# A change to a kernel

A Trainium2 kernel in Tile. Each change is traced through the code before it is run; then its result is given, and at the end why.

## The inputs

From the reference program:

~~~python
D_MODEL = 1024
BATCH = 1
SEQ = 512
DEPTH = 2
DEC_BATCH = 8
DEC_SEQ = 16
PAST_LEN = 512
CHUNK = 64
HEAD_DIM = 64
EPS = 1e-6
A_HEADS = 8
A_WIDTH = A_HEADS * HEAD_DIM
SB_BLOCK = 128
B_HEADS = 4
B_DK = 64
B_DV = 128
B_KW = B_HEADS * B_DK
B_VW = B_HEADS * B_DV
B_GATE_RANK = 16
B_GATE_TEMP = 16.0
GLA_CHUNK = 64
C_HEADS = 16
C_WIDTH = C_HEADS * HEAD_DIM
C_LEFT_CHUNKS = 8
C_WINDOW = C_LEFT_CHUNKS * CHUNK
REL_MIN = -(CHUNK - 1)
REL_MAX = 128
N_REL = REL_MAX - REL_MIN + 1
D_FF = -(-8 * D_MODEL // (3 * 256)) * 256
N_AB = (DEPTH + 1) // 2
N_C = DEPTH // 2
AB_IN = 3 * A_WIDTH + 2 * B_KW + B_VW + B_GATE_RANK + B_VW
AB_OUT = A_WIDTH + B_VW
kernel_name = "hybrid_stickbreak_gla_chunkband_stream_step"
_first_inputs = setup_inputs
_narrow_inputs = setup_inputs
~~~

The reference program's inputs, by name, type and shape:

~~~text
x_prompt: float32 [1, 512, 1024]
x_sample: float32 [8, 16, 1024]
cache_a_k: float32 [1, 8, 512, 8, 64]
cache_a_v: float32 [1, 8, 512, 8, 64]
state_b: float32 [1, 8, 4, 64, 128]
cache_c_k: float32 [1, 8, 512, 16, 64]
cache_c_v: float32 [1, 8, 512, 16, 64]
norm_mix_g: float32 [2, 1024]
norm_ffn_g: float32 [2, 1024]
w_in_ab: float32 [1, 1024, 3088]
w_gate_b: float32 [1, 16, 256]
b_gate_b: float32 [1, 256]
norm_gla_g: float32 [1, 512]
w_out_ab: float32 [1, 1024, 1024]
w_qkv_c: float32 [1, 1024, 3072]
rel_bias_c: float32 [1, 16, 192]
w_out_c: float32 [1, 1024, 1024]
w_ffn_gate: float32 [2, 1024, 2816]
w_ffn_up: float32 [2, 1024, 2816]
w_ffn_down: float32 [2, 2816, 1024]
norm_final_g: float32 [1024]
~~~

## The kernel

This version passes the check below. Parts that the changes do not touch are left out, as marked.

~~~python
from contextlib import ExitStack, contextmanager, nullcontext
import concourse.bass as bass
import concourse.tile as tile
from concourse import mybir
from concourse.masks import make_identity
from concourse._compat import with_exitstack
F32 = mybir.dt.float32
F32R = mybir.dt.float32r
BF16 = mybir.dt.bfloat16
I32 = mybir.dt.int32
AF = mybir.ActivationFunctionType
ALU = mybir.AluOpType
PSUM = bass.MemoryType.PSUM
P = 128
D = 1024
NB = 5
NT = NB * P
SEQ = 512
DB = 8
DS = 16
# ... lines 21 to 30 left out
NKR = 4
NKT = 2
NVR = 5
NWS = 6
# ... lines 35 to 47 stand in the diff
@with_exitstack
def kernel_body(
    ctx: ExitStack,
    tc: tile.TileContext,
    x_prompt, x_sample, cache_a_k, cache_a_v, state_b, cache_c_k, cache_c_v,
    norm_mix_g, norm_ffn_g, w_in_ab, w_gate_b, b_gate_b, norm_gla_g, w_out_ab,
    w_qkv_c, rel_ext, w_out_c, w_ffn_gate, w_ffn_up, w_ffn_down, norm_final_g,
    y_prompt, y_sample, a_k_prompt, a_v_prompt, a_k_sample, a_v_sample,
    b_state_prompt, b_state_sample, c_k_prompt, c_v_prompt, c_k_sample, c_v_sample,
):
    nc = tc.nc
    const = ctx.enter_context(tc.tile_pool(name="const", bufs=1))
    pool = ctx.enter_context(tc.tile_pool(name="pool", bufs=1))
    small = ctx.enter_context(tc.tile_pool(name="small", bufs=4))
    pps = ctx.enter_context(tc.tile_pool(name="pps", bufs=3, space=PSUM))
# ... lines 63 to 81 stand in the diff
            return pools[where].tile(shape, dt, tag=tag, bufs=bufs, name=name)
        return f
    t5 = tagged("t5", N5)
    kr_ = tagged("kr", NKR, "stage")
    kt_ = tagged("kt", NKT, "stage")
# ... lines 87 to 93 stand in the diff
    znew_ = tagged("znew", 2, "stage")
    kf_ = tagged("kf", 2, "stage")
    gt_ = tagged("gt", NGT, "stage")
    u2_ = tagged("u2", 5, "stage")
# ... lines 98 to 105 stand in the diff
    base = [0]
    @contextmanager
    def priority(p):
        old = tc.cur_priority
        if old >= 0:
            base[0] = old
        tc.cur_priority = p
        yield
        tc.cur_priority = old
    @contextmanager
    def plain():
        old = tc.cur_priority
        tc.cur_priority = base[0]
        yield
        tc.cur_priority = old
# ... lines 121 to 135 left out
    def load_g(i):
        src = (norm_mix_g, norm_ffn_g)[i % 2][i // 2]
# ... lines 138 to 174 left out
    xs_flat = x_sample.rearrange("b t d -> (b t) d")
    def x_rows(src_p, src_s, b):
        return src_p[0, b * P:(b + 1) * P, :] if b < 4 else src_s
    last_exp = []
    def rstd_of(xt, sb=None):
        ss = small.tile([P, 2], F32, tag="ss", name="ss")
        for i in range(2):
            j = (sb or ws)([P, 512], "sqj")
            nc.scalar.activation(j, xt[i], AF.Square, scale=1.0 / 32.0, accum_out=ss[:, i:i + 1])
# ... lines 184 to 186 left out
        V = nc.vector
        V.tensor_scalar(v, ss[:, 0:1], ss[:, 1:2], EPS, op0=ALU.add, op1=ALU.add)
        nc.scalar.activation(r, v, AF.Ln)
        last_exp[:] = [nc.scalar.activation(r, r, AF.Exp, scale=-0.5)]
# ... lines 191 to 200 stand in the diff
                nc.tensor.transpose(tp[:, j, :], h[:, j * P:(j + 1) * P], ident)
            for j in range(4):
                c = 4 * i + j
                if len(hT) == 4:
                    d = hT[c // 2][:, c % 2, b * P:(b + 1) * P]
                    if j % 2:
                        nc.vector.tensor_scalar(d, tp[:, j, :], gm[:, gi, c:c + 1], None, op0=ALU.mult)
                    else:
                        nc.scalar.activation(d, tp[:, j, :], AF.Copy, scale=gm[:, gi, c:c + 1])
                    continue
                H = hT[c][:, 0, b * P:(b + 1) * P]
                L = hT[c][:, 1, b * P:(b + 1) * P]
                g = gm[:, gi, c:c + 1]
                nc.scalar.activation(H, tp[:, j, :], AF.Copy, scale=g)
                nc.vector.scalar_tensor_tensor(
                    L, tp[:, j, :], g, H.bitcast(F32), op0=ALU.mult, op1=ALU.subtract)
# ... lines 217 to 220 left out
    def load_raw(src, kc, n, name="raw"):
        raw = pool.tile([P, kc, n], F32, tag="raw", bufs=NRAW, name=name)
        nc.sync.dma_start(raw, src.rearrange("(k p) n -> p k n", p=P))
        return raw
    def split(rawv, kc, n):
        H = pool.tile([P, kc, n], F32R, tag="wh", bufs=NHL, name="wh")
        L = pool.tile([P, kc, n], F32R, tag="wl", bufs=NHL, name="wl")
        nc.scalar.copy(H, rawv)
        nc.vector.tensor_sub(L, rawv, H.bitcast(F32))
        return H, L
    def proj_ws(W, c0, hT, evac, n=P):
        raw = load_raw(W[:, c0:c0 + n], 8, n)
        ps = []
        HL = [split(raw[:, 4 * q:4 * q + 4, :], 4, n) for q in range(2)]
        def half(i):
            s = slice(320 * i, 320 * i + 320)
            ps.append(pp([n, 320], f"pw{i}"))
            for k in range(8):
                H, L = HL[k // 4]
                MM(ps[i], lhsT=H[:, k % 4, :], rhs=hT[k][:, 0, s], start=(k == 0), stop=False)
                MM(ps[i], lhsT=H[:, k % 4, :], rhs=hT[k][:, 1, s], start=False, stop=False)
                MM(ps[i], lhsT=L[:, k % 4, :], rhs=hT[k][:, 0, s], start=False, stop=(k == 7))
        half(0)
        half(1)
# ... lines 245 to 251 stand in the diff
            bs = slice(b * P, (b + 1) * P)
            H, L = HL[k]
            MM(ps[b], lhsT=lhs[k][:, 0, bs], rhs=H, start=(k == 0), stop=False)
            MM(ps[b], lhsT=lhs[k][:, 0, bs], rhs=L, start=False, stop=False)
            MM(ps[b], lhsT=lhs[k][:, 1, bs], rhs=H, start=False, stop=(k == K - 1))
        for k0 in range(0, K, kr):
            m = min(kr, K - k0)
            raw = load_raw(W[k0 * P:(k0 + m) * P, c0:c0 + n], m, n)
            for k in range(k0, k0 + m):
                H, L = split(raw[:, k - k0:k - k0 + 1, :], 1, n)
# ... lines 262 to 269 left out
    def proj_as2(W, c0, n, hT, evac, by_block=False, early=False):
        ps = [pp([P, 2, 256], "pm") for _ in range(3)]
        HL = []
        def mms(b, q):
            bs = slice(b * P, (b + 1) * P)
            d = ps[b // 2][:, b % 2, :n]
            H, L = HL[q]
# ... lines 277 to 283 left out
        for k0 in (0, 4):
            with priority(2 * FIRST + 1000) if early else nullcontext():
                raw = load_raw(W[k0 * P:(k0 + 4) * P, c0:c0 + n], 4, n)
# ... lines 287 to 296 left out
    def evac_q(dst, bd):
        def f(ps):
            n1 = SEQ - 320
            for s, src in ((slice(0, 320), ps[0]), (slice(320, SEQ), ps[1][:, :n1])):
                H = dst[:, 0, s]
# ... lines 302 to 309 left out
    def evac_k(dst, kfd, kout_p, kout_s, hp):
        def f(ps):
            n1 = SEQ - 320
            kf = kf_([P, SEQ], "kf")
            for s, src in ((slice(0, 320), ps[0]), (slice(320, SEQ), ps[1][:, :n1])):
                nc.scalar.copy(kf[:, s], src)
            nc.scalar.copy(kfd, ps[1][:, n1:])
            nc.scalar.copy(dst[:, 0, :], kf)
# ... lines 318 to 328 stand in the diff
            nc.gpsimd.dma_start(
                kout_p.rearrange("(b p) h d -> p b (h d)", p=P)[:, :, cs], kn[:, :4, :])
            nc.gpsimd.dma_start(
                kout_s.rearrange("b t h d -> (b t) (h d)")[:, cs], kn[:, 4, :])
        return f
    def stick_break(n, z, out):
        l = ws([P, n], "l")
        nc.scalar.activation(l, z, AF.Abs)
        nc.scalar.activation(l, l, AF.Exp, scale=-1.0)
        nc.scalar.activation(l, l, AF.Ln, bias=1.0)
        nc.vector.scalar_tensor_tensor(l, z, 0.0, l, op0=ALU.max, op1=ALU.add)
        nc.vector.tensor_tensor_scan(l[:, ::-1], l[:, ::-1], l[:, ::-1], 0.0,
                                     op0=ALU.add, op1=ALU.bypass)
        out = l if out is None else out
        nc.vector.tensor_sub(out, z, l)
        nc.scalar.activation(out, out, AF.Exp)
        return out
    def softmax(n, z, out, bias):
# ... lines 347 to 351 left out
        nc.vector.tensor_scalar(m, m, -1.0, None, op0=ALU.mult)
        nc.scalar.activation(s, s, AF.Exp, bias=m, accum_out=tot)
        nc.vector.reciprocal(tot, tot)
        nc.vector.tensor_scalar(s, s, tot, None, op0=ALU.mult)
        return s
    def attend_prompt(qT, kT, v, c0, odst, weights, mask):
# ... lines 358 to 364 stand in the diff
                    MM(zs[h][:, :n], lhsT=qT[r, i, bs], rhs=kT[r, j, :n], start=(i + j == 0),
                       stop=(i == 1 and not mask))
            if mask:
                for z in zs:
                    MM(z[:, bs], lhsT=identb, rhs=mask_a, start=False, stop=True)
# ... lines 370 to 376 stand in the diff
                tv = t[:, :n].rearrange("p (j t) -> p j t", t=P)
                if h == 0:
                    nc.scalar.copy(wT, tv)
                else:
# ... lines 381 to 387 stand in the diff
                       rhs=wTs[h][:, j, :], start=(j == 0), stop=(j == b))
            nc.vector.tensor_copy(odst[:, bs], o)
    def new_key_scores(qbd, kfs, mask):
        zp = zb([P, DB, DS], "znp")
        for b in range(DB):
            for p in range(4):
                MM(zp[32 * p:32 * p + 32, b, :], lhsT=qbd[:, p, b].rearrange("p h t -> p (h t)"),
                   rhs=kfs[:, p, b * DS:(b + 1) * DS], start=True, stop=True, tile_position=(0, 32 * p))
        zn = znew_([P, DB, DS], "zn")
        if mask is None:
            nc.vector.tensor_copy(zn, zp)
# ... lines 399 to 416 stand in the diff
            if j % 2:
                nc.vector.tensor_copy(kt, tp)
            else:
                nc.scalar.copy(kt, tp)
            for p in range(4):
                MM(z[32 * p:32 * p + 32, j * P:(j + 1) * P], lhsT=qbd[:, p, b].rearrange("p h t -> p (h t)"),
                   rhs=kt[:, p, :], start=True, stop=True, tile_position=(0, 32 * p))
        zs = ws([P, 528], "zsb")
# ... lines 425 to 431 stand in the diff
        wT = ws([P, 4, P], "wTs")
        wT4 = w5([P, P], "wT4")
        for j in range(4):
            nc.tensor.transpose(z[:, j * P:(j + 1) * P], w[:, j * P:(j + 1) * P], ident)
        nc.scalar.copy(wT, z.rearrange("p (j t) -> p j t", t=P))
        nc.tensor.transpose(z[:, 0:P], wn.rearrange("p b t -> p (b t)"), ident)
        nc.scalar.copy(wT4, z[:, 0:P])
        o = z[:, P:2 * P]
        for j in range(NB):
            vj = vr[:, j, :] if j < 4 else vnew
            wj = wT[:, j, :] if j < 4 else wT4
            for p in range(4):
                MM(o[32 * p:32 * p + 32, :], lhsT=wj[:, 32 * p:32 * p + 32], rhs=vj[:, p * P:(p + 1) * P],
                   start=(j == 0), stop=(j == NB - 1), tile_position=(0, 32 * p))
        osb = w5([P, P], "osb")
        nc.vector.tensor_copy(osb, o)
        nc.tensor.transpose(z[:, 2 * P:3 * P], osb, ident)
        ot = z[:, 2 * P:3 * P].rearrange("p (a h t) -> p a h t", a=4, h=2)
        for h in range(2):
# ... lines 451 to 563 stand in the diff
            return t
        st = {}
        def copy(ps):
            t = u2_([P, 320], "u2")
            nc.scalar.copy(t, ps)
            return t
# ... lines 570 to 582 stand in the diff
            s2 = weights(s1, A[0][0], ALU.subtract)
            product(Z, s2, "t2", False)
            q7 = copy(Q)
            st["U"] = copy(Z)
            Y = pp([P, 320], "py")
            s4 = weights(A[0][1], s2, ALU.subtract)
            product(Y, s4, "b22")
            product(Z, s1, "t1", False)
            out(0, 1, Z, copy(Y))
            out(1, 1, Z, q7)
# ... lines 593 to 610 stand in the diff
                            silu.append(nc.scalar.activation(sg[m], sg[m], AF.Silu))
                def out_u(m, n, a, b, sg=sg, gt=gt, up=[None, None]):
                    if up[m] is None:
                        up[m] = ws([P, 2, 320], "up")
                    nc.vector.tensor_add(up[m][:, n, :], a, b)
                    g = gt[m].rearrange("p i (n t) -> p i n t", n=2)
                    s = sg[m][:, n, :]
                    nc.vector.tensor_mul(s, s, up[m][:, n, :])
                    nc.scalar.copy(g[:, 0, n, :], s)
# ... lines 620 to 631 stand in the diff
            if gi == len(GROUPS) - 1:
                with tc.issue_after(silu[-1].ins):
                    nc.scalar.preload_act_table_set(LOGSET)
            for half in range(2):
                last = half == 1 and gi == len(GROUPS) - 1
                def ev(b, ps):
                    nc.vector.tensor_add(xt[b][half], xt[b][half], ps)
                    if last:
                        after(b)
                proj_as(l, w_ffn_down[l][c0 * P:(c0 + G) * P, :], 512 * half, 512, gT, ev,
# ... lines 642 to 655 stand in the diff
    W = w_in = w_in_ab[0]
    vt4 = v4([P, D], "vt4")
    va = vp([P, 4, 512], "va")
    vb = vp([P, 4, 512], "vb")
    kfs = kfs_([P, 4, P], "kfsa")
    qbd = t5([P, 4, DB, 2, DS], "qbda")
    nc.gpsimd.memset(qbd, 0.0)
    oT = [None] * 4
    oS = t5([P, 8, P], "oSa")
# ... lines 665 to 676 left out
    def values(W, c0, vt, v4s, out_p, out_s, cs, first=False):
        for u in range(2):
            us = slice(256 * u, 256 * u + 256)
# ... lines 680 to 683 left out
            proj_as2(W, c0 + 256 * u, 256, hT, ev, by_block=first and u == 0, early=first and u == 0 and W is w_in)
        if out_p is None:
            return
        nc.gpsimd.dma_start(out_p[0, 0].rearrange("(b p) h d -> p b (h d)", p=P)[:, :, cs], vt)
        nc.gpsimd.dma_start(out_s[0].rearrange("b t h d -> (b t) (h d)")[:, cs], v4s)
    msn = const.tile([P, DS], F32, name="msn")
    tp = zb([P, DS], "msnp")
    sel = w5([DS, 8, DS], "sel")
    nc.vector.tensor_copy(sel, ident[:DS, :DS].unsqueeze(1).to_broadcast([DS, 8, DS]))
    mk = w5([DS, DS], "mk")
# ... lines 694 to 706 stand in the diff
        def ev(ps):
            for q in range(2):
                nc.scalar.copy(glrT[:, 320 * q:320 * q + 320], ps[q])
        proj_ws(W, 2560, hT, ev, DS)
        with priority(2 * FIRST):
            for pr in range(2):
                for s in (slice(0, SEQ), slice(SEQ, NT)):
                    up = zb([P, s.stop - s.start], "up")
                    MM(up, lhsT=wgate[:, pr * P:(pr + 1) * P], rhs=glrT[:, s], start=True, stop=True)
# ... lines 716 to 744 left out
    def b_mix(pr, X0):
# ... lines 746 to 773 left out
        tp = zb([P, 4, P], "kdtp")
# ... lines 775 to 777 left out
        tp = zb([P, P], "kdtp2")
# ... lines 779 to 785 left out
        for c in range(8):
            b, o = c // 2, 64 * (c % 2)
            for h in range(2):
                MM(kv[c % 2][64 * h:64 * h + 64, b, :], lhsT=kdn[o:o + 64, b, 64 * h:64 * h + 64],
                   rhs=head_v(vb, h)[o:o + 64, b, :], start=True, stop=True)
        for c in range(8):
            nc.vector.scalar_tensor_tensor(
                S[:, c + 1, :], S[:, c, :], ebl[:, c:c + 1], kv[c % 2][:, c // 2, :],
                op0=ALU.mult, op1=ALU.add)
        nc.gpsimd.dma_start(
            b_state_prompt[0, 0, 2 * pr:2 * pr + 2].rearrange("h k v -> (h k) v"), S[:, 8, :])
        s0v = state_b[0, :, 2 * pr:2 * pr + 2].rearrange("b h k v -> (h k) b v")
        snv = b_state_sample[0, :, 2 * pr:2 * pr + 2].rearrange("b h k v -> (h k) b v")
        S0 = []
        for g in range(2):
            S0.append(kt_([P, 4, P], "S0"))
            with plain():
                nc.sync.dma_start(S0[g], s0v[:, 4 * g:4 * g + 4, :])
            Sn = kr_([P, 4, P], "Sn")
            kdm = kr_([P, 4, P], "kdm")
            nc.vector.tensor_tensor(
                kdm, kdn4.unsqueeze(1).to_broadcast([P, 4, P]),
                rowm[:, 4 * g:4 * g + 4].unsqueeze(2).to_broadcast([P, 4, P]), op=ALU.mult)
            kv = zb([P, 4, P], "kvs")
            for c in range(4):
                for h in range(2):
                    MM(kv[64 * h:64 * h + 64, c, :], lhsT=kdm[:, c, 64 * h:64 * h + 64],
                       rhs=head_v(vt4[:, 512:], h), start=True, stop=True)
            for c in range(4):
                nc.vector.scalar_tensor_tensor(
                    Sn[:, c, :], S0[g][:, c, :], ebl[:, 8 + 4 * g + c:9 + 4 * g + c], kv[:, c, :],
                    op0=ALU.mult, op1=ALU.add)
            nc.gpsimd.dma_start(snv[:, 4 * g:4 * g + 4, :], Sn)
        for h in range(2):
# ... lines 820 to 823 left out
            for b in range(4):
                bs = slice(b * P, (b + 1) * P)
# ... lines 826 to 831 left out
            for b in range(4):
                MM(og[:, b * P:(b + 1) * P], lhsT=head_v(vb, h)[:, b, :], rhs=am[:, b, :],
                   start=True, stop=False)
                for c in range(2):
                    cs = slice(b * P + 64 * c, b * P + 64 * c + 64)
# ... lines 837 to 865 left out
    def step(t):
        k, i = t[0], int(t[1])
        if k == "P":
            a_attend(i, *a_pair(i))
        elif k == "V":
            if i == 0:
                values(W, 1024, va, vt4[:, :512], a_v_prompt, a_v_sample, slice(0, 512), True)
            else:
                values(W, 2048, vb, vt4[:, 512:], None, None, None)
        elif k == "G":
            X1s.extend(b_gates())
        elif k == "K":
            X0[i] = b_qk(i)
        elif k == "M":
            oT[2 + i] = t5([P, 2, SEQ], f"oT{2 + i}")
            with priority(FIRST + MPRI + 10000 * i):
                b_mix(i, X0[i])
        elif k == "R":
            b_r(i)
    X1s = []
# ... lines 886 to 893 stand in the diff
        if not hT2:
            hT2.extend(new_hT("hTc"))
        for i in range(2):
            nc.gpsimd.dma_start(xd[b][:, 512 * i:512 * i + 512], xt[b][i])
        norm_block(xt[b], 2, hT2, b)
    stack.close()
# ... lines 900 to 906 stand in the diff
    qbd = [t5([P, 4, DB, 2, DS], "qbdc") for _ in range(2)]
    for q in qbd:
        nc.gpsimd.memset(q, 0.0)
    kfs = [kfs_([P, 4, P], "kfsc") for _ in range(2)]
    oT = [t5([P, 2, SEQ], f"oTc{i}") for i in range(4)]
    oS = t5([P, 8, P], "oSc")
    relw = rel_ext.shape[1]
    def c_pair(p):
        qT = qk([P, 2, SEQ], "qTc", F32R)
        kT = qk([P, 2, SEQ], "kTc", F32R)
        proj_ws(W, p * P, hT, evac_q(qT, qbd[p // 4][:, p % 4]))
        proj_ws(W, D + p * P, hT, evac_k(kT, kfs[p // 4][:, p % 4, :], c_k_prompt[0, 0], c_k_sample[0], p))
        return qT, kT
    def c_attend(p, qT, kT):
        with priority(FIRST + 200000 + 10000 * p):
            bt = t5([P, 2, SEQ], "bias")
            for h in range(2):
                nc.sync.dma_start(
                    bt[:, h, :], bass.AP(tensor=rel_ext.tensor, offset=(2 * p + h) * relw,
                                         ap=[[1, P], [1, SEQ]]))
            nc.gpsimd.memset(bt[:64, :, :64], NEG)
            attend_prompt(qT, kT, vc[p // 4], (p % 4) * P, oT[p // 2][:, p % 2, :],
                          lambda h, n, z: softmax(n, z, None, bt[:, h, :n][:, ::-1]), False)
# ... lines 930 to 951 stand in the diff
            c_values(half)
        pair = c_pair(p0)
# ... lines 954 to 967 stand in the diff
        y = t5([P, D], "y")
        for i in range(2):
            s = slice(512 * i, 512 * i + 512)
            nc.vector.scalar_tensor_tensor(y[:, s], xt[b][i], r, gf[:, s], op0=ALU.mult, op1=ALU.mult)
# ... lines 972 to 977 stand in the diff
        'w_qkv_c', 'rel_bias_c', 'w_out_c', 'w_ffn_gate', 'w_ffn_up', 'w_ffn_down', 'norm_final_g']
_OUTS = [
    ((1, 512, 1024), 'float32'), ((8, 16, 1024), 'float32'),
# ... lines 981 to 986 left out
def kernel(**inputs):
# ... lines 988 to 994 left out
    for name in _INS:
# ... lines 996 to 999 left out
        args.append(nc.dram_tensor(f"in_{name}_dram", a.shape, _mybir.dt.from_np(a.dtype), kind="ExternalInput").ap())
    for i, (shape, dtype) in enumerate(_OUTS):
        dt = _mybir.dt.from_np(_np.dtype(dtype))
        args.append(nc.dram_tensor(f"out_{i}_dram", shape, dt, kind="ExternalOutput").ap())
# ... lines 1004 to 1007 left out
~~~

## The check

Each version is built for the chip and then run in the instruction-level simulator with its race detector on. The run must end, and the outputs must be finite and agree with the reference within bounds. A version can fail by a data race, a semaphore race, a deadlock, NaN or inf, wrong values, a read of memory that it has not written, or a refusal by the build. The simulator fills memory that was never written with NaN and refuses most reads of bytes that still belong to an earlier tile. Tile gives a tile its slot at its first write; tiles of one tag take their slots in the order in which the code first writes them, while other ready work may be reordered; a deadlock over slots is found when the kernel is built.

## Change 1, to the kernel above

~~~diff
--- before.py
+++ after.py
@@ -35,13 +35,12 @@
 NW5 = 6
 NQK = 4
 NRAW = 2
-NGT = 6
+NGT = 9
 NHL = 4
 TAIL = 4
 ORDER = "V0 P0 G0 P1 K0 V1 M0 P2 K1 R0 M1 R2 P3 R1 R3"
+BANKS = ((1, 2), (2, 1))
 MPRI = 50000
-WHEN = ((20, 20, 20, 20), (4, 8, 12, 15))
-BANKS = (2, 3)
 GROUPS = (6, 6, 6, 4)
 FIRST = -1000000
 LOGSET = "natural_log_exp_and_others"
@@ -63,19 +62,20 @@
     banks = {}
     pools = {"all": pool}
     @contextmanager
-    def mixer_pools(na, nb):
+    def mixer_pools(nt, nb):
         with tc.tile_pool(name="mix", bufs=1, reuse_waits="tile") as m:
             pools["stage"] = m
-            with tc.tile_pool(name="pza", bufs=na, space=PSUM, reuse_waits="tile") as a:
-                with tc.tile_pool(name="pzb", bufs=nb, space=PSUM, reuse_waits="tile") as b:
-                    banks.update(za=a, zb=b)
-                    yield
+            with tc.tile_pool(name="pzz", bufs=1, space=PSUM, reuse_waits="tile") as a:
+                with tc.tile_pool(name="pzt", bufs=nt, space=PSUM, reuse_waits="tile") as t:
+                    with tc.tile_pool(name="pzb", bufs=nb, space=PSUM, reuse_waits="tile") as b:
+                        banks.update(zz=a, zt=t, zb=b)
+                        yield
     @contextmanager
     def ffn_pools():
         with tc.tile_pool(name="ffn", bufs=1, reuse_waits="tile") as m:
             pools["stage"] = m
             with tc.tile_pool(name="pf", bufs=5, space=PSUM, reuse_waits="tile") as a:
-                banks.update(za=a, zb=a)
+                banks.update(zt=a, zb=a)
                 yield
     def tagged(tag, bufs, where="all"):
         def f(shape, name, dt=F32):
@@ -87,7 +87,7 @@
     vr_ = tagged("vr", NVR, "stage")
     ws = tagged("ws", NWS)
     w5 = tagged("w5", NW5, "stage")
-    qk = tagged("qk", NQK)
+    qk = tagged("qk", NQK, "stage")
     vp = tagged("vp", 2, "stage")
     v4 = tagged("v4", 1, "stage")
     kfs_ = tagged("kfs", 2, "stage")
@@ -98,8 +98,11 @@
     sm_ = tagged("sm", 4, "stage")
     def pp(shape, name="pp"):
         return pps.tile(shape, F32, tag="pp", name=name)
-    def za(shape, name="za"):
-        return banks["za"].tile(shape, F32, tag="za", name=name)
+    def zz(name="zz"):
+        t = banks["zz"].tile([P, 2, 512], F32, tag="zz", name=name)
+        return [t[:, 0, :], t[:, 1, :]]
+    def zt(shape, name="zt"):
+        return banks["zt"].tile(shape, F32, tag="zb" if banks["zt"] is banks["zb"] else "zt", name=name)
     def zb(shape, name="zb"):
         return banks["zb"].tile(shape, F32, tag="zb", name=name)
     MM = nc.tensor.matmul
@@ -191,10 +194,10 @@
         V.tensor_scalar(a, r, r, v, op0=ALU.mult, op1=ALU.mult)
         V.tensor_scalar(r, a, -3.0, r, op0=ALU.add, op1=ALU.mult)
         return r
-    def norm_block(xt, gi, hT, b, sb=None, bank=None):
+    def norm_block(xt, gi, hT, b, sb=None):
         r = rstd_of(xt, sb)
         for i in range(2):
-            tp = (bank or za)([P, 4, P], "tp")
+            tp = (zt, zb)[i]([P, 4, P], "tp")
             h = (sb or ws)([P, 512], "h")
             (nc.vector, nc.gpsimd)[i].tensor_scalar(h, xt[i], r, -0.5, op0=ALU.mult, op1=ALU.mult)
             for j in range(4):
@@ -245,7 +248,7 @@
         evac(ps)
     def proj_as(l, W, c0, n, lhs, evac, tail=1):
         K = len(lhs)
-        ps = [pp([P, n], "pn") for _ in range(3)] + [za([P, n], "pn") for _ in range(2)]
+        ps = [pp([P, n], "pn") for _ in range(3)] + [zb([P, n], "pn") for _ in range(2)]
         HL = []
         kr = 2 if n > 340 else 3
         def mms(b, k):
@@ -318,11 +321,11 @@
             nc.vector.tensor_sub(dst[:, 1, :], kf, dst[:, 0, :].bitcast(F32))
             kn = kf_([P, NB, P], "kn")
             with priority(2 * FIRST):
-                tp = zb([P, 4, P], "ktp")
+                tp = zt([P, 4, P], "ktp")
                 for b in range(4):
                     nc.tensor.transpose(tp[:, b, :], kf[:, b * P:(b + 1) * P], ident)
                 nc.vector.tensor_copy(kn[:, :4, :], tp)
-                tp2 = zb([P, P], "ktp2")
+                tp2 = zt([P, P], "ktp2")
                 nc.tensor.transpose(tp2, kfd, ident)
                 nc.vector.tensor_copy(kn[:, 4, :], tp2)
             cs = slice(hp * P, (hp + 1) * P)
@@ -358,7 +361,7 @@
         for b in range(4):
             n = (b + 1) * P
             bs = slice(b * P, n)
-            zs = [za([P, 512], "z") for _ in range(2)]
+            zs = zz("z")
             for i, j in ((0, 0), (0, 1), (1, 0)):
                 for h in range(2):
                     r = slice(64 * h, 64 * h + 64)
@@ -370,7 +373,7 @@
             ws_ = [weights(h, n, zs[h][:, :n]) for h in range(2)]
             wTs, ts = [], []
             for h, w in enumerate(ws_):
-                t = zb([P, 512], "wtp")
+                t = zt([P, 512], "wtp")
                 wT = vr_([P, b + 1, P], "wT")
                 for j in range(b + 1):
                     nc.tensor.transpose(t[:, j * P:(j + 1) * P], w[:, j * P:(j + 1) * P], ident)
@@ -381,7 +384,7 @@
                     nc.vector.tensor_copy(wT, tv)
                 wTs.append(wT)
                 ts.append(t)
-            o = ts[0][:, :P]
+            o = ts[1][:, :P]
             for j in range(b + 1):
                 for h in range(2):
                     MM(o[64 * h:64 * h + 64, :], lhsT=v[:, j, c0 + 64 * h:c0 + 64 * h + 64],
@@ -399,18 +402,17 @@
         else:
             nc.vector.tensor_tensor(zn, zp, mask.unsqueeze(1).to_broadcast([P, DB, DS]), op=ALU.add)
         return zn
-    def attend_sample(ck, cv, b, cs, qbd, zn, vnew, weights, oS):
+    def attend_sample(ck, cv, b, cs, qbd, zn, vnew, weights, oS, z, kttp):
         def rows(src):
             return src[0, b].rearrange("(j p) h d -> p j (h d)", p=P)[:, :, cs]
         vr = vp([P, 4, 512], "vr")
         with plain():
             nc.sync.dma_start(vr, rows(cv))
-        z = za([P, 512], "zs")
         for j in range(4):
             kr = kr_([P, 512], "kr")
             with plain():
                 nc.sync.dma_start(kr, rows(ck)[:, j, :])
-            tp = zb([P, 4, P], "kttp")
+            tp = (zb if kttp[j] == "b" else zt)([P, 4, P], "kttp")
             for p in range(4):
                 nc.tensor.transpose(tp[:, p, :], kr[:, p * P:(p + 1) * P], ident)
             kt = kt_([P, 4, P], "kt")
@@ -425,7 +427,6 @@
         nc.scalar.copy(zs[:, :512], z)
         nc.gpsimd.tensor_copy(zs[:, 512:], zn[:, b, :])
         w = weights(zs)
-        z = zb([P, 512], "zw")
         wn = w5([P, DB, DS], "wn")
         nc.gpsimd.memset(wn, 0.0)
         nc.gpsimd.tensor_copy(wn[:, b, :], w[:, 512:528])
@@ -451,113 +452,98 @@
             r = slice(64 * h, 64 * h + 64)
             nc.vector.tensor_copy(oS[r, :, b * DS:(b + 1) * DS], ot[r, :, h, :])
     oH, oL = [], []
-    def load_x(src, b):
-        t = qk([P, D], "x") if b < 4 else t5([P, D], "x")
+    def load_x(src):
+        t = t5([P, D], "x")
         nc.sync.dma_start(t, src)
         return [t[:, :512], t[:, 512:]]
     def out_split(src, i, s):
         H = oH[i][:, :, s]
         nc.scalar.copy(H, src)
         nc.vector.tensor_sub(oL[i][:, :, s], src, H.bitcast(F32))
-    def out_prompt(W, xt, gi, hT, when):
-        for u in range(4):
-            with priority(when[u]):
-                us = slice(256 * u, 256 * u + 256)
-                ps = [pp([P, 2, 256], "po") for _ in range(2)]
-                HL = []
-                for k0 in (0, 4):
-                    raw = load_raw(W[k0 * P:(k0 + 4) * P, us], 4, 256)
-                    for q in range(2):
-                        HL.append(split(raw[:, 2 * q:2 * q + 2, :], 2, 256))
-                for b2 in range(2):
-                    for q in range(4):
-                        H, L = HL[q]
-                        for b in (2 * b2, 2 * b2 + 1):
-                            bs = slice(b * P, (b + 1) * P)
-                            d = ps[b2][:, b % 2, :]
-                            for i in range(2):
-                                oHc, oLc = oH[q][:, i, bs], oL[q][:, i, bs]
-                                MM(d, lhsT=oHc, rhs=H[:, i, :], start=(q == 0 and i == 0 and b % 2 == 0), stop=False)
-                                MM(d, lhsT=oHc, rhs=L[:, i, :], start=False, stop=False)
-                                MM(d, lhsT=oLc, rhs=H[:, i, :], start=False, stop=(q == 3 and i == 1 and b % 2 == 1))
-                    for b in (2 * b2, 2 * b2 + 1):
-                        x = xt[b][u // 2][:, 256 * (u % 2):256 * (u % 2) + 256]
-                        nc.vector.tensor_add(x, x, ps[b2][:, b % 2, :])
-                        if u == 3:
-                            norm_block(xt[b], gi, hT, b, kf_, pp)
-    def out_sample(W, x4, gi, hT):
-        ps = [za([P, 512], "ps"), zb([P, 512], "ps")]
-        for u in range(2):
-            for k in range(8):
-                raw = kr_([P, 1, 512], "raws")
-                nc.sync.dma_start(raw[:, 0, :], W[k * P:(k + 1) * P, 512 * u:512 * u + 512])
-                H, L = split(raw, 1, 512)
-                H, L = H[:, 0, :], L[:, 0, :]
-                oHc, oLc = oH[k // 2][:, k % 2, SEQ:], oL[k // 2][:, k % 2, SEQ:]
-                MM(ps[u], lhsT=oHc, rhs=H, start=(k == 0), stop=False)
-                MM(ps[u], lhsT=oHc, rhs=L, start=False, stop=False)
-                MM(ps[u], lhsT=oLc, rhs=H, start=False, stop=(k == 7))
-            nc.vector.tensor_add(x4[u], x4[u], ps[u])
-        norm_block(x4, gi, hT, 4)
-    def mixer_end(W, oT, oS, xsrc, gi, hT, sample, when):
+    def out_pass(W, kh, half, x, done=None):
+        HL = []
+        for k0 in (4 * kh, 4 * kh + 2):
+            raw = load_raw(W[k0 * P:(k0 + 2) * P, 512 * half:512 * half + 512], 2, 512)
+            for i in range(2):
+                HL.append(split(raw[:, i:i + 1, :], 1, 512))
+        for b in range(NB):
+            bs = slice(b * P, (b + 1) * P)
+            ps = pp([P, 512], "po")
+            for i in range(4):
+                H, L = HL[i][0][:, 0, :], HL[i][1][:, 0, :]
+                oHc, oLc = oH[2 * kh + i // 2][:, i % 2, bs], oL[2 * kh + i // 2][:, i % 2, bs]
+                MM(ps, lhsT=oHc, rhs=H, start=(i == 0), stop=False)
+                MM(ps, lhsT=oHc, rhs=L, start=False, stop=False)
+                MM(ps, lhsT=oLc, rhs=H, start=False, stop=(i == 3))
+            nc.vector.tensor_add(x[b][half], x[b][half], ps)
+            if done is not None:
+                done(b)
+    def mixer_end(W, oT, oS, xsrc, gi, hT, sample, k0):
         for half in (oH, oL):
-            half[:] = [t5([P, 2, NT], "oHL", F32R) for _ in range(4)]
-        for i in range(4):
-            out_split(oT[i], i, slice(0, SEQ))
-        xt = [load_x(xsrc(b), b) for b in range(4)]
-        sample()
-        out_prompt(W, xt, gi, hT, when)
-        xt.append(load_x(xsrc(4), 4))
-        for i in range(4):
-            out_split(oS[:, 2 * i:2 * i + 2, :], i, slice(SEQ, NT))
-        out_sample(W, xt[4], gi, hT)
-        return xt
+            half[:] = [None] * 4
+        def halves(kh):
+            for i in (2 * kh, 2 * kh + 1):
+                oH[i], oL[i] = [t5([P, 2, NT], "oHL", F32R) for _ in range(2)]
+                out_split(oT[i], i, slice(0, SEQ))
+                out_split(oS[:, 2 * i:2 * i + 2, :], i, slice(SEQ, NT))
+        for st in sample[:4]:
+            st()
+        halves(k0)
+        x = [load_x(xsrc(b)) for b in range(NB)]
+        out_pass(W, k0, 0, x)
+        for st in sample[4:]:
+            st()
+        out_pass(W, k0, 1, x)
+        halves(1 - k0)
+        out_pass(W, 1 - k0, 0, x)
+        out_pass(W, 1 - k0, 1, x, lambda b: norm_block(x[b], gi, hT, b))
+        return x
     def operand(fT):
         n1, n2 = slice(0, 320), slice(320, NT)
-        out = {}
-        def block(nm, srcs):
+        out, t = {}, {}
+        t["b11"] = [fT[kp][:, :, n1] for kp in range(2)]
+        t["b21"] = [fT[2 + kp][:, :, n1] for kp in range(2)]
+        t["b12"] = [fT[kp][:, :, n2] for kp in range(2)]
+        t["b22"] = [fT[2 + kp][:, :, n2] for kp in range(2)]
+        def comb(nm, a, b):
+            t[nm] = []
+            for kp in range(2):
+                x = ws([P, 2, 320], "xs")
+                nc.vector.tensor_sub(x, t[a][kp], t[b][kp])
+                t[nm].append(x)
+        def block(nm, where=t5):
             xs = []
             for kp in range(2):
-                x = t5([P, 2, 2, 320], f"x{nm}", F32R)
-                nc.scalar.copy(x[:, :, 0, :], srcs[kp])
-                nc.vector.tensor_sub(x[:, :, 1, :], srcs[kp], x[:, :, 0, :].bitcast(F32))
+                x = where([P, 2, 2, 320], f"x{nm}", F32R)
+                nc.scalar.copy(x[:, :, 0, :], t[nm][kp])
+                nc.vector.tensor_sub(x[:, :, 1, :], t[nm][kp], x[:, :, 0, :].bitcast(F32))
                 xs.append(x)
             out[nm] = [[xs[k // 2][:, k % 2, i, :] for k in range(4)] for i in range(2)]
-        def comb(a, b):
-            r = []
-            for kp in range(2):
-                t = ws([P, 2, 320], "xs")
-                nc.vector.tensor_sub(t, a[kp], b[kp])
-                r.append(t)
-            return r
-        b11 = [fT[kp][:, :, n1] for kp in range(2)]
-        b21 = [fT[2 + kp][:, :, n1] for kp in range(2)]
-        b12 = [fT[kp][:, :, n2] for kp in range(2)]
-        b22 = [fT[2 + kp][:, :, n2] for kp in range(2)]
-        block("b21", b21)
-        block("b11", b11)
-        t3 = comb(b22, b12)
-        block("t3", t3)
-        t1 = comb(b12, b11)
-        t2 = comb(b22, t1)
-        block("t2", t2)
-        block("b22", b22)
-        block("t1", t1)
-        block("t4", comb(b21, t2))
-        return out
+        return out, comb, block
     def fast_pair(W, c0, X, out):
         r = [pool.tile([P, 4, 256], F32, tag="raw", bufs=NRAW, name="raw"),
              pools["stage"].tile([P, 4, 256], F32, tag="rawf", bufs=2, name="raw")]
         for k in range(2):
             nc.sync.dma_start(r[k], W[512 * k:512 * k + 512, c0:c0 + 256].rearrange("(k p) n -> p k n", p=P))
         A = [[r[k][:, :, P * m:P * m + P] for k in range(2)] for m in range(2)]
-        def product(ps, a, x, first=True):
-            H, L = split(a, 4, P)
+        def product(ps, a, x, first=True, HL=None):
+            H, L = HL or split(a, 4, P)
             for k in range(4):
                 f = dict(skip_group_check=True)
                 MM(ps, lhsT=H[:, k, :], rhs=X[x][0][k], start=(first and k == 0), stop=False, **f)
                 MM(ps, lhsT=H[:, k, :], rhs=X[x][1][k], start=False, stop=False, **f)
                 MM(ps, lhsT=L[:, k, :], rhs=X[x][0][k], start=False, stop=(k == 3), **f)
+        def plain():
+            HL = []
+            def part(n):
+                if n == 0:
+                    HL.extend([split(A[m][k], 4, P) for k in range(2)] for m in range(2))
+                for m in range(2):
+                    ps = zb([P, 320], "pb")
+                    for k in range(2):
+                        product(ps, None, (("b11", "b21"), ("b12", "b22"))[n][k], k == 0, HL[m][k])
+                    out(m, n, ps, None)
+            return part
         def weights(a, b, op):
             t = sm_([P, 4, P], "sw")
             nc.gpsimd.tensor_tensor(t, a, b, op=op)
@@ -570,13 +556,13 @@
         def head():
             st["Y"] = Y = pp([P, 320], "py")
             product(Y, A[0][1], "b21")
-            st["X"] = Z = za([P, 320], "px")
+            st["X"] = Z = zb([P, 320], "px")
             product(Z, A[0][0], "b11")
             st["P"] = copy(Z)
         def body():
             Z = st["X"]
             out(0, 0, st["Y"], st["P"])
-            st["Q"] = Q = za([P, 320], "pq")
+            st["Q"] = Q = zb([P, 320], "pq")
             s3 = weights(A[0][0], A[1][0], ALU.subtract)
             product(Q, s3, "t3")
             s1 = weights(A[1][0], A[1][1], ALU.add)
@@ -593,18 +579,21 @@
         def tail():
             product(st["Q"], A[1][1], "t4", False)
             out(1, 0, st["Q"], st["U"])
-        return head, body, tail
+        return head, body, tail, plain
     def ffn(l, xt, fT, after):
-        X = operand(fT)
+        X, comb, block = operand(fT)
         c0, silu = 0, []
         for gi, G in enumerate(GROUPS):
             gT, mats = [], []
             for c in range(c0, c0 + G, 2):
-                gt = [(t5 if gi % 2 == 0 and c == c0 else gt_)([P, 2, NT], "gT", F32R) for _ in range(2)]
+                gt = [gt_([P, 2, NT], "gT", F32R) for _ in range(2)]
                 gT += gt
                 sg = [ws([P, 2, 320], "sg") for _ in range(2)]
                 def out_g(m, n, a, b, sg=sg, done=[0, 0]):
-                    nc.vector.tensor_add(sg[m][:, n, :], a, b)
+                    if b is None:
+                        nc.scalar.copy(sg[m][:, n, :], a)
+                    else:
+                        nc.vector.tensor_add(sg[m][:, n, :], a, b)
                     done[m] += 1
                     if done[m] == 2:
                         with tc.issue_after(last_exp[0].ins):
@@ -620,12 +609,29 @@
                     nc.vector.tensor_sub(g[:, 1, n, :], s, g[:, 0, n, :].bitcast(F32))
                 for w, o in ((w_ffn_gate, out_g), (w_ffn_up, out_u)):
                     mats.append(fast_pair(w[l], c * P, X, o))
-            for i, (head, body, tail) in enumerate(mats):
-                if i == 0 or not (gi == 0 and i == 1):
+            for i, (head, body, tail, whole) in enumerate(mats):
+                if gi == 0 and i == 0:
+                    part = whole()
+                    block("b11")
+                    block("b21")
+                    part(0)
+                    block("b12", gt_)
+                    block("b22")
+                    part(1)
+                    mats[1][0]()
+                    mats[2][0]()
+                    comb("t3", "b22", "b12")
+                    block("t3")
+                    comb("t1", "b12", "b11")
+                    comb("t2", "b22", "t1")
+                    block("t2")
+                    block("t1")
+                    comb("t4", "b21", "t2")
+                    block("t4", gt_)
+                    continue
+                if gi or i > 2:
                     head()
-                if gi == 0 and i == 0:
-                    mats[1][0]()
-                if i:
+                if i > (gi == 0):
                     mats[i - 1][2]()
                 body()
             mats[-1][2]()
@@ -642,14 +648,14 @@
                         tail=TAIL if last else 1)
             c0 += G
     stack = ExitStack()
-    stack.enter_context(mixer_pools(*BANKS))
+    stack.enter_context(mixer_pools(*BANKS[0]))
     nc.scalar.preload_act_table_set(LOGSET)
     with priority(2 * FIRST):
-        x0 = [load_x(x_rows(x_prompt, xs_flat, 0), 0)]
+        x0 = [load_x(x_rows(x_prompt, xs_flat, 0))]
         load_g(0)
-        x0.append(load_x(x_rows(x_prompt, xs_flat, 1), 1))
+        x0.append(load_x(x_rows(x_prompt, xs_flat, 1)))
     with priority(2 * FIRST + 2000):
-        x0 += [load_x(x_rows(x_prompt, xs_flat, b), b) for b in range(2, NB)]
+        x0 += [load_x(x_rows(x_prompt, xs_flat, b)) for b in range(2, NB)]
     hT = new_hT("hTa")
     for b in range(NB):
         norm_block(x0[b], 0, hT, b)
@@ -694,13 +700,18 @@
     nc.vector.tensor_copy(mk, mask_a[:DS, :DS])
     MM(tp, lhsT=sel.rearrange("p a t -> p (a t)"), rhs=mk, start=True, stop=True)
     nc.vector.tensor_copy(msn, tp)
-    def a_sample():
-        with priority(FIRST + 100000):
-            zn = new_key_scores(qbd, kfs, msn)
-        for b in range(DB):
+    def a_steps():
+        zn, z = [], []
+        def step(b):
+            if b == 0:
+                with priority(FIRST + 100000):
+                    zn.append(new_key_scores(qbd, kfs, msn))
+            if not z:
+                z.extend(zz("zs") + [zt([P, 512], "zs")])
             with priority(FIRST + 100000 + 1000 * (b + 1)):
-                attend_sample(cache_a_k, cache_a_v, b, slice(0, 512), qbd, zn, vt4[:, :512],
-                              lambda zs: stick_break(528, zs, zs), oS[:, :4, :])
+                attend_sample(cache_a_k, cache_a_v, b, slice(0, 512), qbd, zn[0], vt4[:, :512],
+                              lambda zs: stick_break(528, zs, zs), oS[:, :4, :], z.pop(0), "bbbb")
+        return [lambda b=b: step(b) for b in range(DB)]
     def b_gates():
         X1 = [t5([P, 2, NT], "X1") for _ in range(2)]
         glrT = t5([DS, NT], "glrT")
@@ -886,8 +897,7 @@
     for t in ORDER.split():
         step(t)
     hT = new_fT("fT0")
-    xt = mixer_end(w_out_ab[0], oT, oS, lambda b: x_rows(x_prompt, xs_flat, b), 1, hT, a_sample,
-                   [FIRST + 99500 + 1000 * t for t in WHEN[0]])
+    xt = mixer_end(w_out_ab[0], oT, oS, lambda b: x_rows(x_prompt, xs_flat, b), 1, hT, a_steps(), 1)
     xd = tc.dram_tile([NB, P, D], F32, name="xd")
     hT2 = []
     def after0(b):
@@ -900,7 +910,7 @@
     with ffn_pools():
         ffn(0, xt, hT, after0)
     hT = hT2
-    stack.enter_context(mixer_pools(*BANKS))
+    stack.enter_context(mixer_pools(*BANKS[1]))
     W = w_qkv_c[0]
     vt4 = v4([P, D], "vt4c")
     vc = [vp([P, 4, 512], "vc") for _ in range(2)]
@@ -930,22 +940,31 @@
     def c_values(half):
         cs = slice(512 * half, 512 * half + 512)
         values(W, 2 * D + 512 * half, vc[half], vt4[:, cs], c_v_prompt, c_v_sample, cs, half == 0)
-    def c_sample(half):
+    def c_steps(half):
         cs = slice(512 * half, 512 * half + 512)
-        p = FIRST + 300000 + 8000 * half
-        with priority(p):
-            bsam = vr_([P, 528], "bsam")
-            for g in range(8):
-                nc.sync.dma_start(
-                    bsam[16 * g:16 * g + 16, :],
-                    bass.AP(tensor=rel_ext.tensor, offset=(8 * half + g) * relw + 112,
-                            ap=[[1, DS], [1, 528]]))
-            zn = new_key_scores(qbd[half], kfs[half], None)
-        for b in range(DB):
-            with priority(p + 1000 * (b + 1)):
+        st, z = [], []
+        def step(b):
+            if half == 0:
+                z.append(zt([P, 512], "zs"))
+            elif not z:
+                z.extend(zz("zs"))
+            p = FIRST + 200000 + (40000 + 5000 * b + 5500 if half == 0 else 90000 + 1000 * b)
+            if b == 0:
+                with priority(p - 500):
+                    bsam = vr_([P, 528], "bsam")
+                    for g in range(8):
+                        nc.sync.dma_start(
+                            bsam[16 * g:16 * g + 16, :],
+                            bass.AP(tensor=rel_ext.tensor, offset=(8 * half + g) * relw + 112,
+                                    ap=[[1, DS], [1, 528]]))
+                    st.extend((bsam, new_key_scores(qbd[half], kfs[half], None)))
+            bsam, zn = st
+            with priority(p):
                 attend_sample(cache_c_k, cache_c_v, b, cs, qbd[half], zn, vt4[:, cs],
                               lambda zs: softmax(528, zs, zs, bsam[:, ::-1]),
-                              oS[:, 4 * half:4 * half + 4, :])
+                              oS[:, 4 * half:4 * half + 4, :], z.pop(0), "bbbb" if half == 0 else "baba")
+        return [lambda b=b: step(b) for b in range(DB)]
+    steps = []
     for half in range(2):
         p0 = 4 * half
         if half == 0:
@@ -954,14 +973,14 @@
         if half == 1:
             c_values(half)
         c_attend(p0, *pair)
-        for p in range(p0 + 1, p0 + 4):
-            c_attend(p, *c_pair(p))
+        for p in range(p0, p0 + 4):
+            if p > p0:
+                c_attend(p, *c_pair(p))
+            for st in steps[2 * (p - p0):2 * (p - p0) + 2]:
+                st()
+        steps = c_steps(half)
     hT = new_fT("fT1")
-    xt = mixer_end(w_out_c[0], oT, oS, lambda b: xd[b], 3, hT, lambda: [c_sample(h) for h in range(2)],
-                   [FIRST + 299500 + 1000 * t for t in WHEN[1]])
-    gf = t5([P, D], "gf")
-    nc.sync.dma_start(gf, norm_final_g.unsqueeze(0).to_broadcast([P, D]))
-    nc.vector.tensor_scalar(gf, gf, -0.5, None, op0=ALU.mult)
+    xt = mixer_end(w_out_c[0], oT, oS, lambda b: xd[b], 3, hT, steps, 0)
     def after1(b):
         r = rstd_of(xt[b])
         dst = y_prompt[0, b * P:(b + 1) * P, :] if b < 4 else y_sample.rearrange("b t d -> (b t) d")
@@ -972,6 +991,9 @@
         nc.sync.dma_start(dst, y)
     stack.close()
     with ffn_pools():
+        gf = tagged("gf", 1, "stage")([P, D], "gf")
+        nc.sync.dma_start(gf, norm_final_g.unsqueeze(0).to_broadcast([P, D]))
+        nc.vector.tensor_scalar(gf, gf, -0.5, None, op0=ALU.mult)
         ffn(1, xt, hT, after1)
 _INS = ['x_prompt', 'x_sample', 'cache_a_k', 'cache_a_v', 'state_b', 'cache_c_k', 'cache_c_v',
         'norm_mix_g', 'norm_ffn_g', 'w_in_ab', 'w_gate_b', 'b_gate_b', 'norm_gla_g', 'w_out_ab',
~~~

### Trace

1. The diff, in order.
- Constants: `NGT` 6 to 9, `BANKS = ((1, 2), (2, 1))`, `WHEN` removed.
- `mixer_pools`: PSUM pools `pzz` (1 slot), `pzt` (`nt`), `pzb` (`nb`). `ffn_pools`: `zt` and `zb` are one pool of 5.
- `qk` moves to the stage pool. `za` is replaced by `zz` (two views of a [P,2,512] tile) and `zt`.
- `norm_block`, `proj_as`, `evac_k`, `attend_prompt`: PSUM tags change, and `o` moves to `ts[1]`.
- `attend_sample`: takes `z` and `kttp`, and one bank serves both scores and `zw`.
- `load_x` uses t5. `out_pass`/`mixer_end` replace `out_prompt`/`out_sample`.
- `operand`, `fast_pair.plain` and the `ffn` loop: the first matrix uses a direct product, b12 and t4 go to `gt_`.
- `a_steps`, `c_steps`: samples become lists of steps, and C's first half runs among the prompt heads of its second. `gf` moves to the FFN stage.

2. PSUM total. `zz` is 2*512*4 = 4096 B per partition, two banks. Mixer A: pps 3 + 2 + 1 + 2 = 8. Mixer C: 3 + 2 + 2 + 1 = 8. FFN: 3 + 5 = 8. The Trainium skill gives 8 banks of 2 KiB, so all three fit exactly.

3. Does `zt` with one slot deadlock in mixer A's `attend_prompt`? h=0 writes `ts[0]`, and `nc.scalar.copy(wT, tv)` is its last reader. h=1 then needs the slot. With `o = ts[1][:, :P]`, `ts[0]` is not touched later, so it frees. `ts[1]` is copied by VectorE before the `o` matmuls write it, a tracked write-after-read. The old `ts[0]` would have stuck here; the new line does not.

4. Row tiles into one bank. The score matmuls for h=0 and h=1 read partitions 0–63 and 64–127, which are different row tiles. `zz` gives `t[:, 0, :]` and `t[:, 1, :]`, each 2048 B, so they sit in different banks. The collision that the Trainium skill's PSUM page describes for two row tiles in one bank does not arise.

5. `attend_sample` on one bank. The four `tile_position=(0, 32 * p)` matmuls over j=0..3 fill all 512 columns on 128 partitions, then `nc.scalar.copy(zs[:, :512], z)` reads them. Transposes of `w` overwrite `z`, `wT` copies out, `wT4` likewise, then `o = z[:, P:2 * P]` accumulates with its first matmul starting the group. Four column tiles write disjoint quadrants. Later regions are read only after being written. Tile orders each pair.

6. `a_steps` pops. b=0,1,2 take zz0, zz1, zt; b=3,4,5 take a second set; b=6,7 take zz0, zz1, and the last `zt` is never written. A tile gets its slot at its first write, so that one takes none. `kttp` is "bbbb" with 2 zb slots, so step 2 does not need a second `zt`. In code order every earlier tile is released before its successor is needed.

7. `c_steps`. Half 0: `z` is one `zt` of two, `kttp` uses `zb`, whose one slot is released at each copy. Half 1: `z` from `zz`, `kttp` "baba". Eight steps take four pairs exactly. Steps 0,1 run after `c_attend(4)`, 2,3 after 5, up to 6,7 after 7; in half 0 `steps` is empty. `half` is a parameter, so each list keeps its own.

8. `vp` has 2 slots and `vc` holds both. Can the sample's `vr` obtain one during half 1? `vc[0]` is last read by `c_attend(3)`, before `steps` starts. First writes run vc[0], vc[1], vr0, so `vr` takes `vc[0]`'s slot. `bsam` holds one of 5 `vr` slots while two `wT` tiles per block use others. No shortage.

9. `mixer_end` values. A uses `k0`=1: `oT[2]`, `oT[3]`, `oS[:, 4:8]` come from `b_mix`, ready before A's samples finish. C uses `k0`=0: `oS[:, 0:4]` comes from the half-0 steps, already emitted. `out_pass` uses W rows 4*kh..4*kh+3 with `oH[2 * kh + i // 2][:, i % 2, bs]`, the same order. Blocks run 0..4, up to column 640. Four passes cover both halves of K and both column halves. `norm_block` runs only in the last, when x's two halves are complete. Four splits are live, equal to `NHL`=4.

10. t5 demand; the constant `N5` is left out. The old FFN of layer 1 held 14 operand tiles, x for block 4, `gf` and two `gT`: 18, so at least 18 slots exist. The new one, if `new_fT` (unseen) also draws from t5: x 5, fT 4, b11, b21, b22, t3 = 17. After comb t1, fT[0] and fT[1] free: 15, then t2 gives 17, and the first t1 tile gives 18. The second t1 tile would be the 19th.

11. Does that stall at 18? `ws` then holds 2 sg, 2 t1, 2 t2 = 6 of 6. Writing t1's first block frees t1's first `ws` tile, `comb("t4", "b21", "t2")` can write its first tile, and that is fT[2]'s last read, freeing a t5 slot for t1's second tile. Ready work on another tag may go ahead, so it proceeds even at 18.

12. `gt_`: b12 takes 2, read only by `part(1)`. t4 keeps 2 to the end, `gT` takes at most 6: 8 of 9. The next group's `gT` follow the previous `proj_as`.

13. The direct product. `HL[m][k]` is 2 by 2 split pairs, four of four `wh`. `part(0)` uses b11, b21, `part(1)` b12, b22, all blocked before use. `X` is the same dictionary that `block` fills. `out_g` with `b is None` copies the PSUM. `done` reaches 2 after both parts. In group 0 heads 1 and 2 are called early; i=1 skips the missing tail by `i > (gi == 0)`, i=2 calls tail 1, i=3 head 3 and tail 2. pp needs Y1, Y2 and the body's Y: three at most. mats[2]'s raw takes mats[0]'s slot, freed by `part(0)`'s splits.

14. Space. The FFN loses 4*4096 = 16384 B of qk and gains 3*5120 + 4096 = 19456 B, net 3072 B; mixer totals are even. The whole total cannot be formed. `gf` is written inside `ffn_pools` before `after1` runs.

15. `b_mix` now has 2 zb banks instead of 3. Its visible tiles (`kdtp`, `kdtp2`, `kvs`) are each evacuated before the next; `kv[0]`, `kv[1]` make at most two. The allocations of `kv` and `og` are left out and decide nothing here.

16. Weighing. No printed line shows a fault. The residual risks are a slot deadlock in the unseen part of `b_mix` or in t5, then FFN space. The riskiest new access is `vr` loaded while `vc[1]` is live; it is closed by `steps = c_steps(half)` standing after `c_attend(3)`. The forecast is a pass.

Verdict before the run: it passes the check (chance of passing: 73 in 100).

### Result

The version passed the check. It also gave the right result on a Trainium2 chip.

## Why change 1 passed

A near version deadlocked:

~~~text
DeadlockException: Deadlock detected!
Tile wh_4842 (needed by I-4844, InstTensorCopy from kernel.py::227) is waiting for a slot of tag 'wh' (without tag= or offset=, a tile's tag is its name) of pool 'pool' (bufs=4); all of that tag's slots are held by wh_4761, wh_4765, wh_4769, wh_4773.
Tile raw_4733 (needed by I-4735, InstDMACopy from kernel.py::524) is waiting for a slot of tag 'raw' (without tag= or offset=, a tile's tag is its name) of pool 'pool' (bufs=2); all of that tag's slots are held by raw_4721, raw_4729.
[cut]
~~~

From that version to this one (the hunks that bear on the fault; 21 others are left out):

~~~diff
--- before.py
+++ after.py
@@ -615,7 +618,7 @@
                     block("b12", gt_)
                     block("b22")
+                    part(1)
                     mats[1][0]()
                     mats[2][0]()
-                    part(1)
                     comb("t3", "b22", "b12")
                     block("t3")
~~~

The tightest place is the first FFN matrix. `part(0)` splits all of `A[m][k]`: two `m` times two `k` makes four `H`/`L` pairs, and `NHL = 4`. `HL` keeps all four until `part(1)` has multiplied them with b12 and b22. The passing code calls `part(1)` before `mats[1][0]()`, so the four pairs are released before a head calls `split` again.

The near version called both heads first. Its message shows `wh_4842` waiting while `wh_4761`, `wh_4765`, `wh_4769` and `wh_4773` hold all four slots. Likely `wh_4842` is head 1's `H`, written by `nc.scalar.copy(H, rawv)`, and the four holders are `HL`.

Only `part(1)` can release those holders, yet its `pb` tiles come from `zb`, the tag of the heads' `px`. First writes of one tag follow code order, so `pb` must come after `px`, and `px` waits for the heads' splits. That closes the cycle. The `zb` link is read from the code; the printed part of the message does not name it.

The `raw_4733` wait is likely a consequence: matrices 1 and 2 hold both `raw` slots at least until the splits in their heads, which wait for `wh` slots, have read `A[0][0]`.

The deciding rule, Tile's first-write order within a tag plus four `wh` slots, comes from the stated Tile rule and the code, not from a skill page.

The trace in hindsight. The step nearest the cause is 13: it counts "four of four `wh`" and checks that the operands of both parts are "blocked before use". It never asks what happens if a head's `split` precedes `part(1)`, and it leaves out the `zb` order between `px` and `pb`. Step 16 instead ranks `vr` against `vc[1]` as riskiest.

The recounts hold: 8 PSUM banks in each stage, 18 then 19 `t5` tiles, 8 of 9 `gt_`, and 19456 - 16384 = 3072 B.

Steps 10 and 11 lean on the unseen `N5` and `new_fT`, step 14 on a total that cannot be formed, and step 15 on the left-out part of `b_mix`. The pass settles those slot and space doubts for this build.

To carry over. When a change keeps split operands across two calls and they fill every slot of their tag, check that the releasing call comes before any other code that splits, and that its own PSUM tiles do not queue behind that code's tiles in a shared tag.
